# A change to a kernel

A Trainium2 kernel in raw Bass. Each change is traced through the code before it is run; then its result is given, and at the end why.

## The inputs

From the reference program:

~~~python
D_MODEL = 1024
BATCH = 1
SEQ = 512
DEPTH = 2
DEC_BATCH = 1
DEC_SEQ = 256
PAST_LEN = 128
N_MEM = 256
EPS = 1e-6
S5_WIDTH = D_MODEL // 2
S5_GROUP = 16
S5_GROUPS = S5_WIDTH // S5_GROUP
S5_STATE = 64
GLA_HEADS = 4
GLA_DV = (D_MODEL // 2) // GLA_HEADS
GLA_DK = GLA_DV // 2
GLA_RANK = 16
GLA_TAU = 16.0
GLA_CHUNK = 64
GLA_QK = GLA_HEADS * GLA_DK
GLA_V = GLA_HEADS * GLA_DV
EV_COLS = S5_WIDTH + 2 * GLA_QK + 2 * GLA_V + 2 * GLA_RANK
EV_SPLITS = (S5_WIDTH, S5_WIDTH + GLA_QK, S5_WIDTH + 2 * GLA_QK,
             S5_WIDTH + 2 * GLA_QK + GLA_V, S5_WIDTH + 2 * GLA_QK + 2 * GLA_V)
DIFF_HEADS = 8
DIFF_DK = 64
DIFF_DV = 2 * DIFF_DK
Q_BLOCK = 128
X_HEADS = 4
X_DH = D_MODEL // X_HEADS
D_FF = 4 * D_MODEL
N_EVEN = (DEPTH + 1) // 2
N_ODD = DEPTH // 2
kernel_name = "hybrid_s5_gla_diffattn_encoder"
~~~

The reference program's inputs, by name, type and shape:

~~~text
x_prompt: float32 [1, 512, 1024]
x_sample: float32 [1, 256, 1024]
mem_prompt: float32 [1, 256, 1024]
mem_sample: float32 [1, 256, 1024]
norm_mix: float32 [2, 1024]
norm_cross: float32 [2, 1024]
norm_mem: float32 [2, 1024]
norm_mlp: float32 [2, 1024]
ev_w_in: float32 [1, 1024, 2080]
ev_w_out: float32 [1, 1024, 1024]
s5_lambda_re: float32 [1, 2, 32, 64]
s5_lambda_im: float32 [1, 2, 32, 64]
s5_log_step: float32 [1, 2, 32]
s5_b_re: float32 [1, 2, 32, 64, 16]
s5_b_im: float32 [1, 2, 32, 64, 16]
s5_c_re: float32 [1, 2, 32, 16, 64]
s5_c_im: float32 [1, 2, 32, 16, 64]
s5_d: float32 [1, 32, 16]
s5_w_glu: float32 [1, 512, 512]
gla_w_gate: float32 [1, 2, 16, 256]
gla_b_gate: float32 [1, 2, 256]
gla_norm: float32 [1, 128]
od_w_in: float32 [1, 1024, 3072]
od_w_out: float32 [1, 1024, 1024]
diff_q_norm: float32 [1, 64]
diff_k_norm: float32 [1, 64]
diff_lambda_q1: float32 [1, 64]
diff_lambda_k1: float32 [1, 64]
diff_lambda_q2: float32 [1, 64]
diff_lambda_k2: float32 [1, 64]
diff_norm: float32 [1, 128]
x_w_q: float32 [2, 1024, 1024]
x_w_kv: float32 [2, 1024, 2048]
x_w_o: float32 [2, 1024, 1024]
x_q_norm: float32 [2, 256]
x_k_norm: float32 [2, 256]
mlp_w1: float32 [2, 1024, 4096]
mlp_w2: float32 [2, 4096, 1024]
~~~

## The kernel

This version passes the check below. Parts that the changes do not touch are left out, as marked.

~~~python
import math
from collections import deque
from contextlib import ExitStack
from itertools import zip_longest
import numpy as np
import concourse.bass as bass
from concourse import mybir
F32 = mybir.dt.float32
F32R = mybir.dt.float32r
U8 = mybir.dt.uint8
ALU = mybir.AluOpType
ACT = mybir.ActivationFunctionType
AX = mybir.AxisListType
P = 128
D = 1024
KT = D // P
TP, TS = 512, 256
T = TP + TS
TT = T // P
# ... lines 20 to 25 left out
G, NS, GC = 32, 64, 16
SC = 8
NCH = T // SC
GB = 8
NB = G // GB
LAG = 2 * SC - 1
POS = SC + 2
GH, DK, DV, CH = 4, 64, 128, 64
NC12 = T // CH
# ... lines 35 to 62 left out
        self.sem = ctx.enter_context(nc.semaphore(name))
# ... lines 64 to 69 left out
class Chain:
    def __init__(self, sig):
        self.sig = sig
        self.n = 0
        self.eng = None
        self.reg = None
    def start(self, eng):
        self.eng, self.n = eng, 0
# ... lines 78 to 83 left out
    def __call__(self, ins):
        ins.then_inc(self.sig.sem, 1)
        if self.reg is None:
            self.n += 1
            self.eng.wait_ge(self.sig.sem, self.sig.base + self.n)
        else:
            self.in_loop += 1
            self.eng.wait_ge(self.sig.sem, self.reg * self.per + (self.sig.base + self.n + self.in_loop))
    def close(self):
        self.sig.base += self.n
        self.n = 0
def build(nc, params, x_in, mem_in, wt_in, wglu_in, wgate_in, bc_in, tab_in, u_dram, y_dram, k_dram, v_dram, qk_dram, vog_dram,
          lr_dram, out):
    ctx = ExitStack()
    with ctx:
        def sb(name, shape, dt=F32, on=ctx):
            return on.enter_context(nc.sbuf_tensor(name, shape, dt))
        def sig(name):
            return Signal(ctx, nc, name)
        par = sb("par", [P, NPAR])
        x = sb("x", [P, KT, T])
        gains = sb("gains", [P, 16])
        ps = ctx.enter_context(nc.psum_tensor("ps", [P, 8, 512], F32))
        def pcol(name, lo=0, n=None):
# ... lines 108 to 110 left out
        def banks(b, n=T):
            return ps[:, b:b + 2, :].rearrange("p b n -> p (b n)")[:, 0:n]
        dchain = sig("dchain")
        achain = sig("achain")
        dve_chain, act_chain = Chain(dchain), Chain(achain)
        wl_tail = [sig(f"wl{i}") for i in range(NRAW)]
        yd, lr_parked = sig("yd"), sig("lr_parked")
        wh_tail, wr_tail, td_tail = sig("wh"), sig("wr"), sig("td")
# ... lines 119 to 124 left out
        mix_h = sb("mix_h", [P, KT, T], F32R, on=over)
        mix_l = sb("mix_l", [P, KT, T], F32R, on=over)
# ... lines 127 to 129 left out
        def mixer_in():
            NHI = 3
            NT = NT_MIX
            NAT = 4
            fs = ExitStack()
            in_h, in_l = mix_h, mix_l
            mem = sb("mix_mem", [P, KT, TP], on=fs)
            ymem = sb("mix_ymem", [P, TP], on=fs)
            lr = sb("lr", [32, T], on=fs)
            ub = sb("mix_u", [P, 4, T], on=fs)
            sm = sb("s5small", [P, 25, G], on=fs)
            names = ["step", "zr", "zi", "kk", "r", "rh", "sin", "sinh", "cos", "mag", "r8", "lbr", "lbi", "nr", "den", "cr",
                     "ci", "t0", "t1", "t2", "t3", "p2r", "p2i", "p4r", "p4i"]
            S = {n: sm[:, i, :] for i, n in enumerate(names)}
            fine = sb("s5fine", [P, 2, G, 17], on=fs)
            coarse = sb("s5coarse", [P, 2, 6, G], on=fs)
            bbar = sb("bbar", [P, 2, G, GC], on=fs)
            cc = sb("cc", [P, 2, G, GC], on=fs)
            qf = sb("qf", [P, 2, POS, G], on=fs)
            qr = sb("qr", [P, 2, SC, G], on=fs)
            tabs = sb("s5tabs", [P, 2 * (SC + 1) * G + 2 * G * GC], on=fs)
            pw = tabs[:, 0:2 * (SC + 1) * G].rearrange("p (i n g) -> p i n g", i=2, g=G)
            bin_ = tabs[:, 2 * (SC + 1) * G:].rearrange("p (i g c) -> p i g c", i=2, g=G)
            spare2 = [tabs[:, T * i:T * i + T] for i in range(2)]
            dd = sb("dd", [GC, G, GC], on=fs)
            chunkmask = sb("chunkmask", [P, NCH], on=fs)
            cl = sb("cl", [P, 2, GB, POS, GC], on=fs)
            vv = sb("vv", [P, 2, GB, P], on=fs)
            rot = [sb(n, [P, GB, NCH], on=fs) for n in ("rot_re", "rot_im")]
            sq3 = sb("sq3", [P, 3, T], on=fs)
            stage = sb("stage", [P, 3, T], on=fs)
            vst = sb("vst", [P, 2, T], on=fs)
            ubf = ub[:, :, :].rearrange("p k t -> p (k t)")
# ... lines 163 to 173 stand in the diff
            pair = [sq3[:, 0, :], sq3[:, 1, :], sq3[:, 2, :], vvf[:, 0, 0:T]]
            y0 = sq3[:, 0, :]
            stf = stage[:, :, :].rearrange("p k t -> p (k t)")
            vsf = vst[:, :, :].rearrange("p k t -> p (k t)")
            square = [stage[:, 0, :], stage[:, 1, :], stage[:, 2, :], cl[:, 0].rearrange("p g n c -> p (g n c)")[:, 0:T]]
            early = [ubf[:, TP * i:TP * i + TP] for i in range(6)] + [vsf[:, TP * i:TP * i + TP] for i in range(2)]
            mbuf = [vst[:, 0, 0:TP], vst[:, 1, 0:TP], stage[:, 0, 0:TP], stage[:, 1, 0:TP]]
            par_l, bc_l = sig("m_par"), sig("m_bc")
            xl = [sig(f"m_x{i}") for i in range(4)]
            wl = [sig(f"m_w{i}") for i in range(NRAW)]
            wh, wr, td, tf = sig("m_wh"), sig("m_wr"), sig("m_td"), sig("m_tf")
            p_in, p_out = sig("m_pin"), sig("m_pout")
            sqd, acd, ssum, sroot, an, ah, ar = (sig(f"m_{n}") for n in ("sqd", "acd", "ssum", "sroot", "an", "ah", "ar"))
            dec_ready = sig("m_dec")
            ud, ul, t_v, vt_done, vt_ready, cl_ready, lag_done, rt_copied, rt_ready, m_loaded = (sig(f"m_{n}") for n in (
                "ud", "ul", "tv", "vtd", "vtr", "cl", "lag", "rtc", "rtr", "ml"))
            bu_done, st_ready, y_done, y_copied, y_e, y_e2, yg_ready = (sig(f"m_{n}") for n in (
                "bu", "st", "yd", "yc", "ye", "ye2", "ygr"))
            vtile, vcopied = sig("m_vt"), sig("m_vc")
            meml, msq, msum, mroot, man, mah, mar = (sig(f"m_mem{n}") for n in ("l", "sq", "sum", "root", "an", "ah", "ar"))
            parked = [sig(f"m_park{i}") for i in range(3)]
            v_parked = [sig(f"m_vpark{i}") for i in range(2)]
            def is_v(n):
                return 8 <= n < 12
            parks = list(range(4, 16))
            def n_parked(s, n):
                return 16 * sum(1 for t in parks if t < n and t % 3 == s and not is_v(t))
            def g3(a):
                return a.rearrange("p (g j) -> p g j", j=NCH)
            def bc_g(a, n):
                return a.unsqueeze(2).to_broadcast([P, a.shape[1], n])
            def tt(o, a, b, op):
                dve_chain(nc.vector.tensor_tensor(o, a, b, op))
            def ts(o, a, s1, s2, op0, op1=None):
                dve_chain(nc.vector.tensor_scalar(o, a, s1, s2, op0, op1) if op1 is not None
                          else nc.vector.tensor_scalar(o, a, s1, s2, op0))
            def cmul(dr, di, ar_, ai, br, bi, t, conj=False, done=None):
                nc.vector.tensor_tensor(t[0], ar_, br, ALU.mult)
                nc.vector.tensor_tensor(t[1], ai, bi, ALU.mult)
                nc.vector.tensor_tensor(t[2], ar_, bi, ALU.mult)
                dve_chain(nc.vector.tensor_tensor(t[3], ai, br, ALU.mult))
                nc.vector.tensor_tensor(dr, t[0], t[1], ALU.add if conj else ALU.subtract)
                if conj:
                    last = nc.vector.tensor_tensor(di, t[3], t[2], ALU.subtract)
                else:
                    last = nc.vector.tensor_tensor(di, t[3], t[2], ALU.add)
                if done is None:
                    dve_chain(last)
                else:
                    last.then_inc(done.sem, 1)
            def load_weight(eng, n):
                eng.dma_start(wraw[:, n % NRAW, :, :], wt_in[WT["ev"] + n].rearrange("p (k n) -> p k n", k=KT)).then_inc(wl[n % NRAW].sem, 16)
            def load_next(eng, n):
                if n + NRAW < NT:
                    load_weight(eng, n + NRAW)
                else:
                    m = n + NRAW - NT
                    eng.dma_start(wraw[:, n % NRAW, :, :], wt_in[WT["kv0"] + KV_ORDER[m]].rearrange("p (k n) -> p k n", k=KT))\
                        .then_inc(wl_tail[n % NRAW].sem, 16)
# ... lines 233 to 245 stand in the diff
                dst = y_dram[P * b:P * b + P].rearrange("(g c) t j -> t c g j", c=GC)
                for s in range(SC):
                    sp.dma_start(dst[s], g3(yg)[GC * s:GC * s + GC]).then_inc(yd.sem, 16)
            def park(sp, n):
                if n == NT - 1:
                    sp.wait_ge(tf.sem, 2 * NT)
                    sp.dma_start(lr_dram, lr[:, :]).then_inc(lr_parked.sem, 16)
                if n not in parks:
                    return
                if is_v(n):
                    sp.wait_ge(vcopied.sem, n - 7)
                    sp.dma_start(vog_dram[:, 0:4 * T].rearrange("p (j n) -> p j n", n=GH * DV)[:, :, (n - 8) * P:(n - 7) * P],
                                 vst[:, n % 2, :].rearrange("p (j n) -> p j n", n=P)).then_inc(v_parked[n % 2].sem, 16)
                else:
                    sp.wait_ge(tf.sem, 2 * n + 2)
                    dst = qk_dram[:, (n - 4) * T:(n - 3) * T] if n < 8 else vog_dram[:, (n - 8) * T:(n - 7) * T]
                    sp.dma_start(dst, stage[:, n % 3, :]).then_inc(parked[n % 3].sem, 16)
            def pe_tile(pe, n):
                if n < NAT:
                    pe.wait_ge(wl[n % NRAW].sem, 16 * (n // NRAW + 1))
                else:
                    pe.wait_ge(wr.sem, n - NAT + 1)
                if n == NAT:
                    pe.wait_ge(ar.sem, KT)
                m = 32 if n == NT - 1 else P
                for z, (lo, hi) in enumerate(((0, TP), (TP, T))):
                    if n >= 1:
                        pe.wait_ge(tf.sem, 2 * n - 1 + z)
                    for k in range(KT):
                        if n == 0 and z == 0:
                            pe.wait_ge(an.sem, k + 1)
                        if n < NAT:
                            last = nc.tensor.matmul(ps[:, z, 0:hi - lo], wraw[:, n % NRAW, k, :], x[:, k, lo:hi],
                                                    start=(k == 0), stop=(k == KT - 1))
                            continue
                        for j, (w_, x_) in enumerate(((whi[:, n % NHI], in_h), (whi[:, n % NHI], in_l), (wlo[:, n % NRAW], in_h))):
                            last = nc.tensor.matmul(ps[0:m, z, 0:hi - lo], w_[:, k, 0:m], x_[:, k, lo:hi],
                                                    start=(k == 0 and j == 0), stop=(k == KT - 1 and j == 2))
                    last.then_inc(td.sem, 1)
            def pe_turn_v(pe, n):
                if not is_v(n):
                    return
                pe.wait_ge(tf.sem, 2 * n + 2)
                if n > 8:
                    pe.wait_ge(vcopied.sem, n - 8)
                for j in range(TT):
                    last = nc.tensor.transpose(banks(2)[:, j * P:(j + 1) * P], stage[:, n % 3, j * P:(j + 1) * P], ident)
                last.then_inc(vtile.sem, 1)
            def pe_vt(pe, b):
                pe.wait_ge(t_v.sem, b + 1)
                for i in range(2):
                    if i == 1 and b > 0:
                        pe.wait_ge(y_copied.sem, b)
                    for g in range(GB):
                        last = nc.tensor.transpose(banks(6 - 2 * i, 1024)[:, g * P:(g + 1) * P], vv[:, i, g, :], ident)
                    last.then_inc(vt_done.sem, 1)
            def pe_lag(pe, b):
                pe.wait_ge(cl_ready.sem, b + 1)
                pe.wait_ge(vt_ready.sem, 2 * b + 2)
                for g in range(GB):
                    for z in range(2):
                        rows = slice(NS * z, NS * z + NS)
                        lo = 0 if z == 0 else 2
                        for i in range(2):
                            last = nc.tensor.matmul(banks(4 + 2 * z, 1024)[0:GC, g * P:(g + 1) * P], bbar[rows, i, GB * b + g, :],
                                                    cl[rows, i, g, lo:lo + SC, :].rearrange("p n c -> p (n c)"),
                                                    start=(i == 0), stop=(i == 1))
                last.then_inc(lag_done.sem, 1)
            def pe_bu(pe, b):
                pe.wait_ge(ul.sem, 16 * SC * (b + 1))
                if b == 0:
                    pe.wait_ge(rt_ready.sem, 1)
                else:
                    pe.wait_ge(vt_ready.sem, 2 * b + 2)
# ... lines 320 to 334 stand in the diff
                last.then_inc(y_done.sem, 1)
            def high(a, n):
                if n < NAT or n >= NT:
                    return
                a.wait_ge(wl[n % NRAW].sem, 16 * (n // NRAW + 1))
                if n >= NAT + NHI:
                    a.wait_ge(td.sem, 2 * (n - NHI + 1))
                nc.scalar.activation(whi[:, n % NHI, :, :], wraw[:, n % NRAW, :, :], ACT.Copy).then_inc(wh.sem, 1)
            def act_tile(a, n):
                high(a, n + NHI - 1)
                for z, (lo, hi) in enumerate(((0, TP), (TP, T))):
                    a.wait_ge(td.sem, 2 * n + 1 + z)
                    src = ps[:, z, 0:hi - lo]
                    if n < 4:
                        dst, src = (ub[:, n, :].rearrange("p (s j) -> p s j", s=SC)[:, :, lo // SC:hi // SC],
                                    src.rearrange("p (j s) -> p s j", s=SC))
                    elif n == NT - 1:
                        dst, src = lr[:, lo:hi], ps[0:32, z, 0:hi - lo]
                    else:
                        dst = stage[:, n % 3, lo:hi]
                        if z == 0 and n >= 7:
                            if is_v(n - 3):
                                a.wait_ge(vtile.sem, n - 10)
                            else:
                                a.wait_ge(parked[n % 3].sem, n_parked(n % 3, n))
                    nc.scalar.activation(dst, src, ACT.Copy, scale=float(DK ** -0.5) if n in (4, 5) else 1.0).then_inc(tf.sem, 1)
                load_next(a, n)
                if n == NT - 1:
                    for i in range(4):
                        a.dma_start(mem[:, 2 * i:2 * i + 2, :], mem_in[256 * i:256 * i + 256].rearrange("(k p) t -> p k t", p=P))\
                            .then_inc(xl[i].sem, 16)
# ... lines 366 to 372 left out
            def act_vt(a, b):
                for i in range(2):
                    a.wait_ge(vt_done.sem, 2 * b + i + 1)
                    if b == 0 and i == 0:
                        a.wait_ge(ud.sem, 16 * 4)
                    nc.scalar.activation(vT[:, i, :, :].rearrange("p g c -> p (g c)"), banks(6 - 2 * i, 1024), ACT.Copy)\
                        .then_inc(vt_ready.sem, 1)
# ... lines 380 to 395 left out
            lagf = banks(4, 1024)[0:GC].rearrange("c (g n d) -> c g n d", g=GB, n=SC)
            lagb = banks(6, 1024)[0:GC].rearrange("c (g n d) -> c g n d", g=GB, n=SC)
            def act_rt(a, b):
                a.wait_ge(lag_done.sem, b + 1)
                if b > 0:
                    a.wait_ge(m_loaded.sem, 16 * SC * b)
                nc.scalar.activation(rt[:, :, SC:LAG, :], lagf[:, :, 1:SC, :], ACT.Copy)
                nc.scalar.activation(rt[:, :, 0:SC, :], lagb, ACT.Copy).then_inc(rt_copied.sem, 1)
            def act_y(a, b):
                a.wait_ge(y_done.sem, b + 1)
                if b > 0:
                    a.wait_ge(yg_ready.sem, b)
                yp = banks(4, 1024).rearrange("p (g j) -> p g j", j=P)[:, :, 0:NCH]
                nc.scalar.activation(g3(ge), yp, ACT.Square, scale=math.sqrt(0.044715))
                nc.scalar.activation(g3(ysb), yp, ACT.Copy).then_inc(y_copied.sem, 1)
            def act_tanh(a, b):
                a.wait_ge(y_e.sem, b + 1)
                nc.scalar.activation(ge, ge, ACT.Tanh, scale=math.sqrt(2.0 / math.pi)).then_inc(y_e2.sem, 1)
            def low(v, n):
                if n >= NT:
                    return
                v.wait_ge(wh.sem, n - NAT + 1)
                nc.vector.tensor_tensor(wlo[:, n % NRAW, :, :], wraw[:, n % NRAW, :, :], whi[:, n % NHI, :, :].bitcast(F32), ALU.subtract)\
                    .then_inc(wr.sem, 1)
            def dve_vv(v, b):
                spare = stf if b == 0 else ubf
                tc = [spare[:, GB * P * i:GB * P * i + GB * P] for i in range(2)]
                for h in range(2):
                    hs = slice(GB * b + 4 * h, GB * b + 4 * h + 4)
                    bb = [bbar[:, i, hs, :].unsqueeze(2).to_broadcast([P, 4, SC, GC]) for i in range(2)]
                    qq = [qr[:, i, :, hs].rearrange("p n g -> p g n").unsqueeze(3).to_broadcast([P, 4, SC, GC]) for i in range(2)]
                    ta = [t_[:, 512 * j:512 * j + 4 * P].rearrange("p (g n c) -> p g n c", g=4, n=SC) for t_ in tc for j in range(2)]
# ... lines 428 to 434 stand in the diff
                for h in halves:
                    hs = slice(GB * b + 4 * h, GB * b + 4 * h + 4)
                    cb = [cc[:, i, hs, :].unsqueeze(2).to_broadcast([P, 4, POS, GC]) for i in range(2)]
                    qb = [qf[:, i, :, hs].rearrange("p n g -> p g n").unsqueeze(3).to_broadcast([P, 4, POS, GC]) for i in range(2)]
                    o = [cl[:, i, 4 * h:4 * h + 4] for i in range(2)]
                    for i, op in ((0, ALU.add), (1, ALU.subtract)):
                        nc.vector.tensor_tensor(o[i], cb[0], qb[i], ALU.mult)
                        dve_chain(nc.vector.tensor_tensor(tmp, cb[1], qb[1 - i], ALU.mult))
                        last = nc.vector.tensor_tensor(o[i], o[i], tmp, op)
                        if h == 1 and i == 1:
                            last.then_inc(cl_ready.sem, 1)
                        else:
                            dve_chain(last)
            def dve_rot(v, b):
                gs = slice(GB * b, GB * b + GB)
                four = [t_.rearrange("p (g a c) -> p g a c", g=GB, c=16) for t_ in spare2]
                o = [t_[:, :, :].rearrange("p g (a c) -> p g a c", c=16) for t_ in rot]
                f = [fine[:, i, gs, 0:16].unsqueeze(2).to_broadcast([P, GB, 6, 16]) for i in range(2)]
                c = [coarse[:, i, :, gs].rearrange("p a g -> p g a").unsqueeze(3).to_broadcast([P, GB, 6, 16]) for i in range(2)]
                nc.vector.tensor_tensor(o[0], f[0], c[0], ALU.mult)
                nc.vector.tensor_tensor(four[0], f[1], c[1], ALU.mult)
                nc.vector.tensor_tensor(o[1], f[0], c[1], ALU.mult)
                dve_chain(nc.vector.tensor_tensor(four[1], f[1], c[0], ALU.mult))
                nc.vector.tensor_tensor(o[0], o[0], four[0], ALU.subtract)
                dve_chain(nc.vector.tensor_tensor(o[1], o[1], four[1], ALU.add))
            def dve_rt(v, b):
                v.wait_ge(rt_copied.sem, b + 1)
                dve_chain(nc.vector.tensor_tensor(rt[:, :, SC - 1, :], rt[:, :, SC - 1, :], lagf[:, :, 0, :], ALU.add))
                nc.vector.tensor_tensor(rt[:, :, SC - 1, :], rt[:, :, SC - 1, :], dd[:, GB * b:GB * b + GB, :], ALU.add)\
                    .then_inc(rt_ready.sem, 1)
            def dve_input(v, b):
                v.wait_ge(bu_done.sem, b + 1)
                bur = banks(4, 1024).rearrange("p (g j) -> p g j", j=P)[:, :, 0:NCH]
                bui = banks(6, 1024).rearrange("p (g j) -> p g j", j=P)[:, :, 0:NCH]
                er, ei = rot[0][:, :, :], rot[1][:, :, :]
                cmul(g3(z_[0]), g3(z_[1]), bur, bui, er, ei, [g3(t_) for t_ in tmpA], conj=True)
            def dve_scan(v, b):
# ... lines 472 to 476 left out
                nc.vector.tensor_tensor(g3(tmpA[0]), g3(z_[0]), er, ALU.mult)
                nc.vector.tensor_tensor(g3(tmpA[1]), g3(z_[1]), ei, ALU.mult)
                nc.vector.tensor_tensor(g3(tmpA[2]), g3(z_[0]), ei, ALU.mult)
                dve_chain(nc.vector.tensor_tensor(g3(tmpA[3]), g3(z_[1]), er, ALU.mult))
            def dve_states(v, b):
                for i, op in ((0, ALU.subtract), (1, ALU.add)):
                    o, a_, b_ = g3(z_[i]), g3(tmpA[2 * i]), g3(tmpA[2 * i + 1])
                    nc.vector.tensor_tensor(o[0:NS, :, 1:NCH], a_[0:NS, :, 0:NCH - 1], b_[0:NS, :, 0:NCH - 1], op)
                    dve_chain(nc.vector.tensor_tensor(o[NS:P, :, 0:NCH - 1], a_[NS:P, :, NCH - 2::-1], b_[NS:P, :, NCH - 2::-1], op))
                    nc.vector.memset(o[0:NS, :, 0:1], 0.0)
                    nc.vector.memset(o[NS:P, :, NCH - 1:NCH], 0.0)
                    nc.vector.memset(o[0:NS, :, TP // SC:TP // SC + 1], 0.0)
                    last = nc.vector.memset(o[NS:P, :, TP // SC - 1:TP // SC], 0.0)
# ... lines 490 to 510 left out
                    v.wait_ge(mar.sem, k - len(mbuf) + 1)
                nc.vector.scalar_tensor_tensor(mbuf[k % len(mbuf)], mem[:, k, :], pcol("mem0", k, 1), ymem[:, :], ALU.mult, ALU.mult)\
                    .then_inc(man.sem, 1)
            def dve_mem_residue(v, k):
                v.wait_ge(mah.sem, k + 1)
                nc.vector.tensor_tensor(in_lP[:, k, :], mbuf[k % len(mbuf)], in_hP[:, k, :].bitcast(F32), ALU.subtract).then_inc(mar.sem, 1)
            TILES = [(6, 7), (8, 9, 10), (11, 12, 13), (14, 15, 16)]
            with nc.Block() as block:
                @block.sync
                def _(sp):
                    sp.dma_start(par[:, :], params).then_inc(par_l.sem, 16)
                    for i in range(4):
                        sp.dma_start(x[:, 2 * i:2 * i + 2, :], x_in[256 * i:256 * i + 256].rearrange("(k p) t -> p k t", p=P))\
                            .then_inc(xl[i].sem, 16)
                    sp.dma_start(ubf[:, 0:6 * TP].rearrange("p (k t) -> p k t", t=TP), mem_in[0:6 * P].rearrange("(k p) t -> p k t", p=P))\
                        .then_inc(meml.sem, 16)
                    sp.dma_start(vsf[:, 0:2 * TP].rearrange("p (k t) -> p k t", t=TP), mem_in[6 * P:8 * P].rearrange("(k p) t -> p k t", p=P))\
                        .then_inc(meml.sem, 16)
                    load_weight(sp, 0)
                    load_weight(sp, 1)
                    sp.dma_start(bin_[:, :, :, :], bc_in[0:2].rearrange("i p (g c) -> p i g c", c=GC)).then_inc(bc_l.sem, 16)
                    sp.dma_start(cc[:, :, :, :], bc_in[2:4].rearrange("i p (g c) -> p i g c", c=GC)).then_inc(bc_l.sem, 16)
                    lo = TAB["chunkmask"][0]
                    sp.dma_start(chunkmask[:, :], tab_in[:, lo:lo + NCH]).then_inc(bc_l.sem, 16)
                    for n in range(2, NRAW):
                        load_weight(sp, n)
                    for n in range(4):
                        sp.wait_ge(tf.sem, 2 * n + 2)
                        sp.dma_start(u_dram[P * n:P * n + P].rearrange("p s j -> p (s j)"), ub[:, n, :]).then_inc(ud.sem, 16)
                    sp.wait_ge(ud.sem, 64)
                    sp.wait_ge(ar.sem, KT)
# ... lines 542 to 559 stand in the diff
                    for i in range(3):
                        sp.wait_ge(parked[i].sem, n_parked(i, NT))
                    for i in range(2):
                        sp.wait_ge(v_parked[i].sem, 32)
                    sp.wait_ge(lr_parked.sem, 16)
                @block.tensor
                def _(pe):
                    for i in range(4):
                        pe.wait_ge(acd.sem, i + 1)
                        nc.tensor.matmul(ps[:, 2, :], ones, pair[i][:, 0:512], start=(i == 0), stop=(i == 3))
                        last = nc.tensor.matmul(ps[:, 3, 0:TS], ones, pair[i][:, 512:T], start=(i == 0), stop=(i == 3))
                    last.then_inc(ssum.sem, 1)
                    for k in range(KT):
                        pe.wait_ge(msq.sem, k + 1)
                        last = nc.tensor.matmul(ps[:, 4, :], ones, early[k], start=(k == 0), stop=(k == KT - 1))
                    last.then_inc(msum.sem, 1)
                    for n in range(4):
                        pe_tile(pe, n)
                    pe_vt(pe, 0)
                    pe_tile(pe, 4)
                    pe_lag(pe, 0)
                    pe_tile(pe, 5)
                    before = [5]
                    def tile(n):
                        pe_tile(pe, n)
                        pe_turn_v(pe, before[0])
                        before[0] = n
                    pe_bu(pe, 0)
                    tile(6)
                    tile(7)
                    pe_y(pe, 0)
                    for b in range(1, NB):
# ... lines 592 to 608 left out
                def _(a):
# ... lines 610 to 631 left out
                        nc.scalar.activation(early[k], early[k], ACT.Square).then_inc(msq.sem, 1)
                    a.wait_ge(msum.sem, 1)
                    act_chain(nc.scalar.activation(ymem[:, :], ps[:, 4, :], ACT.Ln, bias=pcol("eps"), scale=1.0 / D))
                    nc.scalar.activation(ymem[:, :], ymem[:, :], ACT.Exp, scale=-0.5).then_inc(mroot.sem, 1)
                    for k in range(KT):
                        a.wait_ge(an.sem, k + 1)
                        nc.scalar.activation(in_h[:, k, :], x[:, k, :], ACT.Copy).then_inc(ah.sem, 1)
                    for n in range(4):
                        act_tile(a, n)
                    act_vt(a, 0)
                    a.wait_ge(ar.sem, KT)
                    a.wait_ge(bc_l.sem, 48)
                    act_dec(a, 0)
                    act_tile(a, 4)
                    act_rt(a, 0)
                    act_tile(a, 5)
                    before = [5]
                    def tile(n):
                        act_tile(a, n)
                        act_v(a, before[0])
                        before[0] = n
                    tile(6)
                    tile(7)
                    act_y(a, 0)
                    for b in range(1, NB):
                        t1, t2, t3 = TILES[b]
                        act_vt(a, b)
                        act_dec(a, b)
                        tile(t1)
                        act_tanh(a, b - 1)
                        tile(t2)
# ... lines 663 to 668 stand in the diff
                            for k in range(6):
                                act_mem(a, k)
                        act_y(a, b)
                    act_mem(a, 6)
                    act_mem(a, 7)
                    act_tanh(a, NB - 1)
                    nc.scalar.preload_act_table_set("natural_log_exp_and_others")
                    act_chain.close()
                @block.vector
                def _(v):
                    dve_chain.start(v)
                    v.wait_ge(par_l.sem, 16)
                    v.wait_ge(p_in.sem, 1)
                    tt(S["zr"], pcol("lre"), S["step"], ALU.mult)
                    tt(S["zi"], pcol("lim"), S["step"], ALU.mult)
                    ts(S["kk"], S["zi"], 1.0 / (2 * math.pi), MAGIC, ALU.mult, ALU.add)
                    ts(S["kk"], S["kk"], -MAGIC, None, ALU.add)
                    dve_chain(nc.vector.scalar_tensor_tensor(S["r"], S["kk"], -TWO_PI_HI, S["zi"], ALU.mult, ALU.add))
                    dve_chain(nc.vector.scalar_tensor_tensor(S["r"], S["kk"], -TWO_PI_LO, S["r"], ALU.mult, ALU.add))
                    nc.vector.tensor_scalar(S["r"], S["r"], 3.1415925, -3.1415925, ALU.min, ALU.max).then_inc(p_out.sem, 1)
                    v.wait_ge(p_in.sem, 2)
                    tmp = [S[f"t{i}"] for i in range(4)]
                    tt(S["t0"], S["sinh"], S["sinh"], ALU.mult)
                    ts(S["cos"], S["t0"], -2.0, 1.0, ALU.mult, ALU.add)
                    tt(S["lbr"], S["mag"], S["cos"], ALU.mult)
                    tt(S["lbi"], S["mag"], S["sin"], ALU.mult)
                    ts(S["nr"], S["lbr"], -1.0, None, ALU.add)
                    tt(S["t0"], pcol("lre"), pcol("lre"), ALU.mult)
                    tt(S["t1"], pcol("lim"), pcol("lim"), ALU.mult)
                    tt(S["den"], S["t0"], S["t1"], ALU.add)
# ... lines 699 to 725 left out
                    for i in range(2):
                        nc.vector.memset(qf[0:NS, i, SC + 1, :], 0.0)
                        nc.vector.memset(qf[NS:P, i, 0, :], 0.0)
                        nc.vector.tensor_copy(qf[0:NS, i, 0:SC + 1, :], pw[0:NS, i, :, :])
                        nc.vector.tensor_copy(qf[NS:P, i, 1:POS, :], pw[NS:P, i, ::-1, :])
                        nc.vector.tensor_copy(qr[NS:P, i, :, :], pw[NS:P, i, 0:SC, :])
                        last = nc.vector.tensor_copy(qr[0:NS, i, ::-1, :], pw[0:NS, i, 0:SC, :])
# ... lines 733 to 735 left out
                    t3 = [sq3[:, 1 + i // 2, (i % 2) * 384:(i % 2) * 384 + 256].rearrange("p (g c) -> p g c", c=GC) for i in range(4)]
                    for h in range(2):
                        gs = slice(16 * h, 16 * h + 16)
                        cmul(bbar[:, 0, gs, :], bbar[:, 1, gs, :], bin_[:, 0, gs, :], bin_[:, 1, gs, :],
                             bc_g(S["cr"][:, gs], GC), bc_g(S["ci"][:, gs], GC), t3)
# ... lines 741 to 745 left out
                    v.wait_ge(t_v.sem, 1)
# ... lines 747 to 766 left out
                    dve_chain(nc.vector.tensor_tensor(dd[:, :, :], pcol("s5d")[0:GC].unsqueeze(2).to_broadcast([GC, G, GC]),
                                                      ident[0:GC, 0:GC].unsqueeze(1).to_broadcast([GC, G, GC]), ALU.mult))
# ... lines 769 to 781 left out
                    for b in range(1, NB):
# ... lines 783 to 804 left out
                    dve_gelu(v, NB - 1)
                    dve_gelu_end(v, NB - 1)
# ... lines 807 to 811 left out
        def trunk_tail(mem, ymem):
# ... lines 813 to 829 left out
            in_h = {"P": in_hP, "S": sb("in_hS", [P, KT, TS], F32R, on=fl)}
            in_l = {"P": in_lP, "S": sb("in_lS", [P, KT, TS], F32R, on=fl)}
# ... lines 832 to 866 left out
            lr = dist[0:32, 0:T]
# ... lines 868 to 876 left out
            tf = [sig(f"tf{i}") for i in range(2)]
            gs = {g: {n: sig(f"{n}_{g}") for n in ("sqd", "acd", "ssum", "sroot", "snew", "an", "ah", "ar", "ap", "hx",
                                                   "qad", "tqd", "vtr", "vcp", "kvl", "kad", "ksc")} for g in "PS"}
            gs["F"] = {n: sig(f"{n}_F") for n in ("sqd", "ssum", "sroot", "snew", "an")}
            sc_done, neg, expd, prob, tr, trc, outd, ofree = (sig(f"att_{n}") for n in (
                "sc", "neg", "exp", "prob", "tr", "trc", "out", "ofree"))
            lam_a, disl = sig("lam_a"), sig("disl")
            stored = sig("stored")
            lrl, yl, mkl = sig("lrl"), sig("yl"), sig("mkl")
            qkl, ogl, xl = ({g: sig(f"{n}_{g}") for g in "PS"} for n in ("qkl", "ogl", "xl"))
            glud, glx, gle, gld = sig("glud"), sig("glx"), sig("gle"), sig("gld")
            zd, ein, eout, din, dout, krd, qrd, ktd, ktr, scd, scr, kvd, wrd, ood, oor, fsig = (sig(f"gla_{n}") for n in (
                "zd", "ein", "eout", "din", "dout", "krd", "qrd", "ktd", "ktr", "scd", "scr", "kvd", "wrd", "ood", "oor", "fsig"))
            kout, vout = ([sig(f"{n}{i}") for i in range(2)] for n in ("kout", "vout"))
# ... lines 891 to 899 left out
            class Norm:
                def __init__(self, g, gain, src=None, root=None, stat=True):
                    z = gs[g]
                    self.g, self.gain, self.src = g, gain, x[:, :, cols(g)] if src is None else src
# ... lines 904 to 954 left out
            class Gla:
# ... lines 956 to 966 left out
                def src(self, k):
# ... lines 968 to 977 left out
            class Memory:
                def __init__(self, layer, ready):
# ... lines 980 to 983 left out
                    self.vtr, self.vcp = z["vtr"].take(KT), z["vcp"].take(KT)
# ... lines 985 to 989 left out
            class Product:
                def __init__(self, kind, g, w0, ready, n=KT, rhs=None, norm=None, up=None, layer=0):
# ... lines 992 to 1001 left out
                    if kind == "qkv":
# ... lines 1003 to 1007 left out
                        self.vtr, self.vcp = z["vtr"].take(KT), z["vcp"].take(KT)
# ... lines 1009 to 1025 left out
            def norm_steps(nm, cuts):
                r = [[("nstat", nm), ("napply", nm, 0, cuts[0])]]
                for j, hi in enumerate(cuts):
                    r.append([("nfin", nm, cuts[j - 1] if j else 0, hi)])
                    if hi < KT:
                        r[-1].append(("napply", nm, hi, cuts[j + 1]))
# ... lines 1032 to 1213 left out
            def load_kv(eng, g, layer):
                for i in range(2):
                    eng.wait_ge(kout[i].sem, (layer + 1) * 32 * XH // 2)
                    eng.wait_ge(vout[i].sem, (layer + 1) * 32 * KT // 2)
                eng.dma_start(km[g], k_dram[layer, GI[g]].rearrange("p (k m) -> p k m", k=KT)).then_inc(gs[g]["kvl"].sem, 16)
                eng.dma_start(vm[g], v_dram[layer, GI[g]].rearrange("p (j d) -> p j d", j=2)).then_inc(gs[g]["kvl"].sem, 16)
# ... lines 1220 to 1247 left out
            def pe_post(pe, t):
# ... lines 1249 to 1265 left out
                if prod.kind == "mem" and i >= KT:
# ... lines 1267 to 1270 left out
                    last.then_inc(z["vtr"].sem, 1)
# ... lines 1272 to 1276 left out
                if prod.kind == "qkv" and i >= 16:
# ... lines 1278 to 1282 left out
                    last.then_inc(z["vtr"].sem, 1)
# ... lines 1284 to 1388 left out
            def act_square(a, nm, i, src):
# ... lines 1390 to 1392 left out
                nc.scalar.activation(ring[nm.g][:, i % 2, :], src, ACT.Square).then_inc(z["sqd"].sem, 1)
            def act_tile(a, t):
# ... lines 1395 to 1401 left out
                elif prod.kind == "mem":
                    h, j = i % KT // 2, i % 2
                    a.wait_ge(td.sem, m + 1)
                    if i < KT:
                        if h >= 1:
                            a.wait_ge(z["vtr"].sem, prod.vtr + 2 * h - 1 + j)
# ... lines 1408 to 1423 left out
                elif prod.kind == "qkv":
# ... lines 1425 to 1427 left out
                    if i >= 18:
                        a.wait_ge(z["vtr"].sem, prod.vtr + i - 17)
# ... lines 1430 to 1446 left out
            def act_fin(a, nm, lo, hi):
# ... lines 1448 to 1450 left out
                for k in range(lo, hi):
# ... lines 1452 to 1537 left out
            def dve_post(v, t):
# ... lines 1539 to 1550 left out
                if prod.kind == "mem" and i >= KT:
                    v.wait_ge(z["vtr"].sem, prod.vtr + i - KT + 1)
# ... lines 1553 to 1563 left out
                if prod.kind == "qkv" and i >= 16:
                    v.wait_ge(z["vtr"].sem, prod.vtr + i - 15)
                    nc.vector.tensor_copy(dv[g][:, :, (i - 16) * P:(i - 15) * P], ps[:, 5, 0:N[g]].rearrange("p (b n) -> p b n", n=P))\
                        .then_inc(z["vcp"].sem, 1)
            def dve_apply(v, nm, lo, hi):
                g, z = nm.g, gs[nm.g]
                for k in range(lo, hi):
                    if k >= 2:
                        v.wait_ge(z["ar"].sem, nm.ar + k - 1)
                    nc.vector.scalar_tensor_tensor(ring[g][:, k % 2, :], nm.src[:, k, :], pcol(nm.gain, k, 1), nm.root[:, :],
                                                   ALU.mult, ALU.mult).then_inc(z["an"].sem, 1)
            def dve_fin(v, nm, lo, hi):
                g, z = nm.g, gs[nm.g]
                for k in range(lo, hi):
# ... lines 1578 to 1599 left out
            def dve_cross_out(v, a, t):
                g = a.g
                if 0 <= t - 2 < a.n:
# ... lines 1603 to 1606 left out
                    src = ps[:, 7, :].rearrange("p (j n) -> p j n", j=2)
                    to = slice(half * 256, half * 256 + 256)
                    dve_chain(nc.vector.tensor_copy(in_h[g][:, 2 * h:2 * h + 2, to], src))
                    nc.vector.tensor_tensor(in_l[g][:, 2 * h:2 * h + 2, to], src, in_h[g][:, 2 * h:2 * h + 2, to].bitcast(F32),
# ... lines 1611 to 1673 left out
            def act_glu(a, o, k):
# ... lines 1675 to 1682 left out
                nc.scalar.activation(e_[:, TP:T], ps[:, b + 1, 0:TS], ACT.Exp, scale=-0.5).then_inc(glx.sem, 1)
# ... lines 1684 to 1906 left out
            def act_split(a, gl_, lo, hi):
                z = gs[gl_.g]
                for k in range(lo, hi):
# ... lines 1910 to 1915 left out
                    nc.scalar.activation(in_h[gl_.g][:, k, :], gl_.src(k), ACT.Copy).then_inc(z["ah"].sem, 1)
            def dve_split(v, gl_, lo, hi):
                z = gs[gl_.g]
                for k in range(lo, hi):
                    v.wait_ge(z["ah"].sem, gl_.ah + k + 1)
                    nc.vector.tensor_tensor(in_l[gl_.g][:, k, :], gl_.src(k), in_h[gl_.g][:, k, :].bitcast(F32), ALU.subtract)\
                        .then_inc(z["ar"].sem, 1)
            def load_gates(a, g, n):
                a.wait_ge(ood.sem, n)
                a.dma_start(og[g], vog_dram[:, 4 * T:8 * T].rearrange("p (h t) -> p h t", h=GH)[:, :, cols(g)]).then_inc(ogl[g].sem, 16)
# ... lines 1926 to 1934 left out
            with nc.Block() as block:
                @block.sync
                def _(sp):
                    sp.dma_start(lr, lr_dram).then_inc(lrl.sem, 16)
                    sp.wait_ge(yd.sem, 16 * SC * NB)
# ... lines 1940 to 1942 left out
                    def load_qkv(g):
                        sp.dma_start(qk[g], qk_dram.rearrange("p (k t) -> p k t", k=4)[:, :, cols(g)]).then_inc(qkl[g].sem, 16)
                        sp.dma_start(vtok[g], vog_dram[:, 0:4 * T].rearrange("p (j n) -> p j n", n=GH * DV)
# ... lines 1946 to 2038 left out
                                    a.wait_ge(gs["P"]["ar"].sem, gl["P"].ar + KT)
# ... lines 2040 to 2106 left out
def kernel(**inputs):
# ... lines 2108 to 2112 left out
    def cols(v):
        return v.reshape(-1, P).T
# ... lines 2115 to 2122 left out
    for name, src in (("dq", "diff_q_norm"), ("dk", "diff_k_norm")):
        put(name, _np.concatenate([w[src][0], w[src][0]])[:, None])
# ... lines 2125 to 2131 left out
    put("lstep", _np.repeat(w["s5_log_step"][0], NS, axis=0))
    put("s5d", w["s5_d"][0].T)
    put("eps", _np.full((P, 1), EPS, _np.float32))
    put("one", _np.ones((P, 1), _np.float32))
    mask = _np.ones((P, NCH), _np.float32)
    mask[:NS, [0, TP // SC]] = 0
    mask[NS:, [0, TS // SC]] = 0
# ... lines 2139 to 2142 left out
    b_ri = [w[n][0].transpose(0, 2, 1, 3).reshape(P, G * GC) for n in ("s5_b_re", "s5_b_im")]
    c_ri = [w[n][0].transpose(0, 3, 1, 2).reshape(P, G * GC) for n in ("s5_c_re", "s5_c_im")]
# ... lines 2145 to 2164 left out
    arrays = {
        "params": par,
        "x_in": _np.concatenate([w["x_prompt"][0], w["x_sample"][0]], 0).T,
        "mem_in": _np.concatenate([w["mem_prompt"][0], w["mem_sample"][0]], 0).T,
# ... lines 2169 to 2177 left out
    scratch = [nc.dram_tensor(n, (512, SC, NCH), F32, kind="Internal").ap() for n in ("u_scratch", "y_scratch")]
    scratch += [nc.dram_tensor(n, (DEPTH, 2, P, 2048), F32, kind="Internal").ap() for n in ("k_scratch", "v_scratch")]
    scratch += [nc.dram_tensor(n, (P, w_ * T), F32, kind="Internal").ap() for n, w_ in (("qk_scratch", 4), ("vog_scratch", 8))]
    scratch.append(nc.dram_tensor("lr_scratch", (32, T), F32, kind="Internal").ap())
    out = nc.dram_tensor("y_out", (D, T), F32, kind="ExternalOutput").ap()
    build(nc, *args, *scratch, out)
    r = _run(nc, [arrays], core_ids=[0])
    y = r.results[0]["y_out"].T
    return (y[None, :TP], y[None, TP:])
~~~

## The check

Each version is built for the chip and then run in the instruction-level simulator with its race detector on. The run must end, and the outputs must be finite and agree with the reference within bounds. A version can fail by a data race, a semaphore race, a deadlock, NaN or inf, wrong values, a read of memory that it has not written, or a refusal by the build. The simulator fills memory that was never written with NaN and refuses most reads of bytes that still belong to an earlier tile. The race detector takes semaphore waits and drains, with what follows from them, as order. Queue order serves between TensorE's matmuls and transposes, except in the row-tile case below; on another engine it does not order a compute instruction's write after an earlier compute instruction's read, whatever the distance. It also counts as data races, when nothing orders them, two engines on one PSUM bank and 32-partition quadrant, reads included; two matmuls from different row tiles of one tiling mode into one bank and quadrant; and two Pool instructions in which different Q7 cores both read or both write the same 16 partitions, the cores being counted from each operand's start partition. A wait on an engine's compute instruction covers its earlier compute instructions. Most reads of SBUF or PSUM bytes last written under another tensor's name are refused, padding included.

## Change 1, to the kernel above

~~~diff
--- before.py
+++ after.py
@@ -163,11 +163,11 @@
             vT = ubf[:, 0:2 * GB * P].rearrange("p (i g c) -> p i g c", i=2, g=GB)
             mt = ubf[:, 2 * GB * P:3 * GB * P].rearrange("p (g c) -> p g c", g=GB)
             xf = x[:, :, :].rearrange("p k t -> p (k t)")
-            u2 = x[:, 0, :].rearrange("p (g j) -> p g j", j=NCH)
             dec = x[:, 1, :]
             z_ = [x[:, 2, :], x[:, 3, :]]
             rt = xf[0:GC, 4 * T:4 * T + GB * LAG * GC].rearrange("p (g n c) -> p g n c", g=GB, n=LAG)
             free_words = xf[:, 4 * T + GB * LAG * GC:8 * T]
+            u2 = [w.rearrange("p (g j) -> p g j", j=NCH) for w in (x[:, 0, :], free_words[:, 0:T])]
             vvf = vv[:, :, :, :].rearrange("p i g c -> p i (g c)")
             tmpA = [spare2[0], vvf[:, 0, 0:T], vvf[:, 1, 0:T], spare2[1]]
             ysb, ge, yg = sq3[:, 0, :], sq3[:, 1, :], sq3[:, 2, :]
@@ -233,13 +233,13 @@
             def load_u(sp, b):
                 src = u_dram[P * b:P * b + P].rearrange("(g c) s j -> s c g j", c=GC)
                 for s in range(SC):
-                    sp.dma_start(u2[GC * s:GC * s + GC], src[s]).then_inc(ul.sem, 16)
-            def load_mt(sp, b):
-                sp.wait_ge(rt_ready.sem, b + 1)
+                    sp.dma_start(u2[b % 2][GC * s:GC * s + GC], src[s]).then_inc(ul.sem, 16)
+            def load_mt(eng, b, lo=0, hi=SC):
+                eng.wait_ge(rt_ready.sem, b + 1)
                 if b > 0:
-                    sp.wait_ge(y_done.sem, b)
-                for s in range(SC):
-                    sp.dma_start(mt[GC * s:GC * s + GC, :, :], rt[:, :, SC - 1 - s:2 * SC - 1 - s, :].rearrange("c g t d -> c g (t d)"))\
+                    eng.wait_ge(y_done.sem, b)
+                for s in range(lo, hi):
+                    eng.dma_start(mt[GC * s:GC * s + GC, :, :], rt[:, :, SC - 1 - s:2 * SC - 1 - s, :].rearrange("c g t d -> c g (t d)"))\
                         .then_inc(m_loaded.sem, 16)
             def store_y(sp, b):
                 sp.wait_ge(yg_ready.sem, b + 1)
@@ -320,15 +320,15 @@
                 for i in range(2):
                     for g in range(GB):
                         o = banks(4 + 2 * i, 1024)[:, g * P:g * P + NCH]
-                        nc.tensor.matmul(o[0:NS], vT[:, i, g, 0:NS], u2[:, g, :], start=True, stop=True)
-                        last = nc.tensor.matmul(o[NS:P], vT[:, i, g, NS:P], u2[:, g, ::-1], start=True, stop=True)
+                        nc.tensor.matmul(o[0:NS], vT[:, i, g, 0:NS], u2[b % 2][:, g, :], start=True, stop=True)
+                        last = nc.tensor.matmul(o[NS:P], vT[:, i, g, NS:P], u2[b % 2][:, g, ::-1], start=True, stop=True)
                 last.then_inc(bu_done.sem, 1)
             def pe_y(pe, b):
                 pe.wait_ge(m_loaded.sem, 16 * SC * (b + 1))
                 pe.wait_ge(st_ready.sem, b + 1)
                 for g in range(GB):
                     o = banks(4, 1024)[:, g * P:g * P + NCH]
-                    nc.tensor.matmul(o, mt[:, g, :], u2[:, g, :], start=True, stop=False)
+                    nc.tensor.matmul(o, mt[:, g, :], u2[b % 2][:, g, :], start=True, stop=False)
                     for i in range(2):
                         last = nc.tensor.matmul(o, cl[:, i, g, 1:SC + 1, :].rearrange("p n c -> p (n c)"),
                                                 g3(z_[i])[:, g, :], start=False, stop=(i == 1))
@@ -428,7 +428,7 @@
                     o = [vv[:, i, 4 * h:4 * h + 4, :].rearrange("p g (n c) -> p g n c", n=SC) for i in range(2)]
                     cmul(o[0], o[1], bb[0], bb[1], qq[0], qq[1], ta, done=t_v if h else None)
             def dve_cl(v, b, halves=(0, 1)):
-                spare = stf if b == 0 else free_words
+                spare = stf if b == 0 else tmpA[0]
                 tmp = spare[:, 0:4 * POS * GC].rearrange("p (g n c) -> p g n c", g=4, n=POS)
                 if b > 0:
                     v.wait_ge(y_done.sem, b)
@@ -542,18 +542,20 @@
                     load_u(sp, 0)
                     park(sp, 4)
                     load_mt(sp, 0)
+                    load_u(sp, 1)
                     park(sp, 5)
                     park(sp, 6)
                     park(sp, 7)
                     for b in range(1, NB):
-                        sp.wait_ge(y_done.sem, b)
-                        load_u(sp, b)
                         if b > 1:
                             park(sp, TILES[b - 1][2])
                         store_y(sp, b - 1)
                         t1, t2, t3 = TILES[b]
                         park(sp, t1)
-                        load_mt(sp, b)
+                        load_mt(sp, b, 0, SC // 2)
+                        if b + 1 < NB:
+                            sp.wait_ge(y_done.sem, b)
+                            load_u(sp, b + 1)
                         park(sp, t2)
                     park(sp, NT - 1)
                     store_y(sp, NB - 1)
@@ -663,6 +665,7 @@
                         act_rt(a, b)
                         if b == NB - 1:
                             high_tail(a, 0)
+                        load_mt(a, b, SC // 2, SC)
                         tile(t3)
                         if b == NB - 1:
                             high_tail(a, 1)
~~~

### Trace

1. The diff, hunk by hunk.
   - Hunk 1: `u2` becomes a list of two views, `x[:, 0, :]` and `free_words[:, 0:T]`.
   - Hunk 2: `load_u` writes `u2[b % 2]` and still increments `ul`. `load_mt` takes an engine and a range of `s`, on `m_loaded`.
   - Hunk 3: `pe_bu` and `pe_y` read `u2[b % 2]`.
   - Hunk 4: the `dve_cl` scratch for b > 0 moves from `free_words` to `tmpA[0]`.
   - Hunk 5: on sync, `load_u(sp, 1)` follows `load_mt(sp, 0)`. `load_u(b + 1)` follows the first half of `load_mt(b)`, and the old `wait_ge(y_done, b)` before `load_u(b)` goes.
   - Hunk 6: the scalar queue issues `load_mt(a, b, SC // 2, SC)`.

2. Shapes of the second buffer. `4 * T` is 3072 words and `GB * LAG * GC` is 8·15·16 = 1920, so `free_words` runs from word 4992 to 6144, which is 1152 words. `u2[1]` takes 4992 to 5760, which is 768 words = 8·96, as the rearrange by `j=NCH` needs. `rt` ends at 4992, so the two do not overlap. `z_` and `dec` lie in rows 1 to 3. No allocation grows.

3. Does `load_u(1)` overwrite live `x`? Words 4992 to 5759 lie in `x[:, 6, :]` and `x[:, 7, :]`. The matmuls with `n < NAT` read them for tiles 0 to 3, and the split reads them through `ah` and `ar`. The sync engine has already passed `sp.wait_ge(ud.sem, 64)`, whose stores follow `tf` ≥ 8, and `sp.wait_ge(ar.sem, KT)`. Those reads are over, so the first write into `u2[1]` is ordered.

4. Reuse of a slot. `load_u(b + 1)` writes the slot that `pe_bu(b - 1)` and `pe_y(b - 1)` read. `sp.wait_ge(y_done.sem, b)` stands before it, and `y_done` = b is raised by the last matmul of `pe_y(b - 1)`. For b = 1, `load_u(2)` writes `u2[0]` after `pe_y(0)`. For b = 3, the guard `b + 1 < NB` stops the loads. In bytes, the double buffer holds.

5. The scratch in `dve_cl`. It needs 4·10·16 = 640 words, and `tmpA[0]` has 768. `dve_states` reads `tmpA[0]`, and its instructions are followed by a `dve_chain` wait. For b > 0, `dve_cl` also waits `y_done` ≥ b, which comes after the states of b − 1. The printed calls do not show whether a `dve_cl(b)` half falls between the products of `dve_scan(b)` and `dve_states(b)`. That order is in lines left out, so nothing is concluded from it.

6. The split of `load_mt`. Four DMAs come from sync and four from scalar, so each batch still gives 16·8 = 128 to `m_loaded`. `pe_y(b)` waits 128(b + 1), the full sum. Can batch b + 1 add before that wait? It is held by `eng.wait_ge(y_done.sem, b)` with the next b, and `pe_y` raises that after its own `m_loaded` wait. Both queues carry this wait, so the counts do not mix. The scalar engine's wait on `rt_ready` ≥ b + 1 comes after its own `act_rt(b)`, so `rt_copied` has been raised by then; the printed lines show no cycle.

7. The same question for `ul`: can a later batch add to the count before the earlier wait? `load_u(0)` issues eight DMAs, bringing `ul` to 128 when all have landed. Sync then does `park(sp, 4)`, which waits `tf` ≥ 10 and, through a DMA, raises `parked[1]`. `load_mt(sp, 0)` waits `rt_ready` ≥ 1 and issues eight DMAs on `m_loaded`. Then `load_u(sp, 1)` issues eight DMAs, each adding 16 to `ul`.
   The reader is `pe.wait_ge(ul.sem, 16 * SC * (b + 1))` with b = 0, which is `ul` ≥ 128.

8. What could prove `load_u(0)` landed before `load_u(1)` is issued? There are two candidates.
   - `tf` ≥ 10 comes from tile 4, whose matmuls read `mix_h`, `mix_l` and the weights. None of them reads `u2`.
   - `rt_ready` = 1 comes from `dve_rt(0)` after `act_rt(0)` after `pe_lag(0)`. That chain waits on `cl_ready` and `vt_ready` and reads `bbar` and `cl`. On the tensor queue `pe_lag(pe, 0)` stands before `pe_tile(pe, 5)`, and `pe_bu(pe, 0)` after both, so the `ul` wait is later than `pe_lag(0)`, this chain's part on the tensor queue.
   Sync itself has no printed wait on `ul`. Neither candidate orders the two batches.

9. Does the shared queue order them? The Trainium skill's page on DMA says that completion is not FIFO per issuing engine. It also says that two DMAs in flight on one semaphore can meet a wait before the earlier one has landed. With seven DMAs of batch 0 complete (112) and one of batch 1 complete (16), `ul` reads 128. `pe_bu(0)` would then start with 16 partitions of `u2[0]` not yet loaded. The old code held `load_u(1)` behind `y_done` ≥ 1, which follows `pe_bu(0)` in tensor order. Hunk 5 removed that hold.

10. Later trips. For b = 1, `load_u(2)` follows `rt_ready` ≥ 2 and `y_done` ≥ 1. Whether `pe_bu(1)` has passed its wait of 256 by then depends on where it stands relative to `pe_lag(1)`, in tensor lines left out. If it precedes the lag, these trips close. The first trip does not need those lines.

11. Weighing. Buffer slots, `m_loaded` and shapes close on printed waits. The open item is `ul` ≥ 128 with 256 of increments unordered against it. The missing order exists on every schedule, even if the data happens to land in time. The forecast is a semaphore race at `pe_bu(0)`, with stale reads of `u2[0]` as its consequence.

Verdict before the run: it fails with a semaphore race (chance of passing: 8 in 100).

### Result

The version failed with a semaphore race.

~~~text
SemaphoreRace: SP (I-96) increments semaphore 138:m_ul from 128 to 144 and is not ordered after PE (I-473)'s wait for it >= 128, which can be met by SP (I-77) (incremented it to 16), SP (I-78) (incremented it to 32), SP (I-79) (incremented it to 48), SP (I-80) (incremented it to 64), SP (I-81) (incremented it to 80), SP (I-82) (incremented it to 96), SP (I-83) (incremented it to 112), SP (I-84) (incremented it to 128) and also by SP (I-78) (incremented it to 32), SP (I-79) (incremented it to 48), SP (I-80) (incremented it to 64), SP (I-81) (incremented it to 80), SP (I-82) (incremented it to 96), SP (I-83) (incremented it to 112), SP (I-84) (incremented it to 128) and this update: on hardware the wait may pass after either.
~~~

## Trying a fix

Step 9 found it: I-96, from `load_u(1)`, can stand in for one of I-77 to I-84 at the `ul` ≥ 128 wait. Later increments must follow the counted ones; a sync wait on `ul` inside `load_u` supplies that on every trip and keeps the prefetch.

~~~diff
--- before.py
+++ after.py
@@ -233,4 +233,6 @@
             def load_u(sp, b):
                 src = u_dram[P * b:P * b + P].rearrange("(g c) s j -> s c g j", c=GC)
+                if b > 0:
+                    sp.wait_ge(ul.sem, 16 * SC * b)
                 for s in range(SC):
                     sp.dma_start(u2[b % 2][GC * s:GC * s + GC], src[s]).then_inc(ul.sem, 16)
~~~

Batch b adds to `ul` only after sync has seen 128·b, so every increment follows those that an earlier `pe_bu` wait counts. The wait depends only on loads already issued, so it adds no cycle, and it needs no new semaphore. What remains is a fault hidden behind this one: the `tmpA[0]` scratch in `dve_cl`, whose place among the left-out calls is unknown, or the scalar engine's new wait on `rt_ready`. Chance of passing: 80 in 100.

The patched version passed the check.

The pass confirms that the wait on `ul` inside `load_u` ends the race on this check; a chip run was not made. The patch cures the fault: each batch's increments follow those of the batch before. It gives up having two `u` loads in flight and keeps both buffers and the early issue. "Later increments must follow the counted ones" is too strict: coming after the wait also serves. Later trips were not tested alone.

## Why change 1 failed

The message reports that I-96 is not ordered after the wait. The rule for a wait for at least a count is that an increment that the wait did not count is safe when ordered after that wait, or after the increments the wait counted. Before the change, `sp.wait_ge(y_done.sem, b)` stood before `load_u(b)`, and on the tensor queue `pe_y(0)` follows `pe_bu(0)`, so the first condition held for `load_u(1)`; change 1 left neither in place. The patched version supplies the second.

A chip could read stale `u2[0]`: the Trainium skill's page on DMA says that when two DMAs in flight share a semaphore, the later one's early engine completions can fill the count before the earlier has landed, and it reports partitions read stale. On a chip the count can fill here by single engines' increments, not by whole DMAs as in step 9.

The trace in hindsight. Steps 7 to 9 decided it, and they hold: they found no wait on `ul` from sync and no chain from `tf` or `rt_ready` to it. Step 6's split into four DMAs from sync and four from scalar is false for batch 0, whose eight `load_mt` DMAs all come from sync; its sum of 128 stands. Step 5 (the scratch in `tmpA[0]`) and step 10 (the later trips) rested on left-out lines and said so. The patched version keeps the `tmpA[0]` scratch and the split `load_mt`, so its pass settles step 5's doubt and step 6's counts for the check. Step 10's doubt stays open for the failing version, since the patch orders every later batch behind the one before it.

To carry over. When a change lets a DMA load be issued before the earlier load's consumer has waited, check whether both loads increment one semaphore; if they do, and the consumer's wait counts only the earlier load, issue the later load only after the consumer's wait or after the earlier load's full count, or let the wait take the full sum of both, or give each slot in flight its own semaphore with its own wait count.
